# A change to a kernel

A Trainium2 kernel in Tile. Each change is traced through the code before it is run; then its result is given, and at the end why.

## The inputs

From the reference program:

~~~python
D_MODEL = 1024
BATCH = 1
SEQ = 256
DEPTH = 1
ATT_HEADS = 8
ATT_HEAD_DIM = 128
ATT_WIDTH = ATT_HEADS * ATT_HEAD_DIM
MOBA_BLOCK = 256
MOBA_TOPK = 3
Q_CHUNK = 128
ROPE_THETA = 500000.0
ROPE_DIM = ATT_HEAD_DIM // 4
GDN_HEADS = 8
GDN_KDIM = 128
GDN_VDIM = 128
GDN_KWIDTH = GDN_HEADS * GDN_KDIM
GDN_VWIDTH = GDN_HEADS * GDN_VDIM
CONV_WIDTH = 4
GDN_CHUNK = 64
EPS = 1e-6
NEG = -1e30
IN_SPLITS = [ATT_WIDTH, ATT_WIDTH, ATT_WIDTH, ATT_WIDTH,
             GDN_KWIDTH, GDN_KWIDTH, GDN_VWIDTH, GDN_VWIDTH,
             GDN_HEADS, GDN_HEADS,
             D_MODEL, D_MODEL]
IN_COLS = int(sum(IN_SPLITS))
IN_OFFSETS = [int(o) for o in np.cumsum(IN_SPLITS)[:-1]]
PLE_DIM = 256
MLA_HEADS = 8
MLA_NOPE_DIM = 64
MLA_ROPE_DIM = 32
MLA_V_DIM = 64
Q_LORA_RANK = 384
KV_LORA_RANK = 256
SB_HEADS = 8
SB_HEAD_DIM = 64
MLA_WIDTH = MLA_HEADS * MLA_V_DIM
SB_WIDTH = SB_HEADS * SB_HEAD_DIM
MIX_WIDTH = MLA_WIDTH + SB_WIDTH
ROPE_THETA_2 = 10000.0
Q_BLOCK = 128
def setup_inputs(seed=0):
    out = dict(first_inputs(seed))
    for name, value in second_inputs(seed + 1).items():
        if name != "x":
            out[name + "_2"] = value
    return out
def setup_inputs(seed=0):
    import zlib
    import numpy as np
    out = dict(_drawn_inputs(seed))
    spreads = {}
    factors = {'b_router_2': 2.797, 'b_gu_2': 8.0, 'b_dn_2': 8.0, 'g_ple_2': 22.497}
    for name, (base, spread) in spreads.items():
        noise = np.random.default_rng([zlib.crc32(name.encode()), seed]).standard_normal(out[name].shape)
        drawn = base * np.exp(spread * noise) if base else spread * noise
        out[name] = __import__('jax').numpy.asarray(drawn.astype(out[name].dtype))
    for name, factor in factors.items():
        out[name] = (out[name] * factor).astype(out[name].dtype)
    return out
~~~

## The kernel

This version passes the check below. Parts that the changes do not touch are left out, as marked.

~~~python
from contextlib import ExitStack
import concourse.bass as bass
import concourse.tile as tile
from concourse import mybir
from concourse._compat import with_exitstack
F32 = mybir.dt.float32
F32R = mybir.dt.float32r
I32 = mybir.dt.int32
U32 = mybir.dt.uint32
AF = mybir.ActivationFunctionType
ALU = mybir.AluOpType
AX = mybir.AxisListType
P = 128
S = 256
D = 1024
# ... lines 16 to 46 left out
    off, at = {}, 0
# ... lines 48 to 54 left out
def tile_net(ctx: ExitStack, tc: tile.TileContext, a: dict, dbg=None):
    nc = tc.nc
    V, A, G, T, SY = nc.vector, nc.scalar, nc.gpsimd, nc.tensor, nc.sync
    dbg = dbg or {}
    cst = ctx.enter_context(tc.tile_pool(name="cst", bufs=1))
    st = ctx.enter_context(tc.tile_pool(name="st", bufs=1))
    sm = ctx.enter_context(tc.tile_pool(name="sm", bufs=4))
    hres = cst.tile([P, 2, D], F32, name="hres")
    xsrc = a["x"][0].rearrange("(t p) d -> p t d", p=P)
    SY.dma_start(hres[:, 0], xsrc[:, 0])
    cuts = [0, _COFF["iota"][0], _COFF["ones"][0], _CARR.shape[1]]
    ctab = [cst.tile([P, cuts[i + 1] - cuts[i]], F32, name=f"C{i}") for i in range(2)]
    SY.dma_start(ctab[0], a["const"][:, :cuts[1]])
    def cc(k):
        o, n = _COFF[k]
        i = max(i for i in range(3) if cuts[i] <= o)
        return ctab[i][:, o - cuts[i]:o - cuts[i] + n]
    ident = cc("ident")
    RAW, HL = 3, 2
    raws = [(st, "raw", RAW)]
    parts = [(st, HL)]
# ... lines 76 to 82 stand in the diff
            for pool, name, nb in raws:
                if i < nb:
                    break
                i -= nb
# ... lines 87 to 93 stand in the diff
            raw = load(src, kc, n)
        i = count[1] % sum(n_ for _, n_ in parts)
        count[1] += 1
        pool, nb = parts[0] if i < parts[0][1] else parts[1]
        hi = pool.tile([P, 2048], F32R, name="whi", bufs=nb)
        lo = pool.tile([P, 2048], F32R, name="wlo", bufs=nb)
        m = kc * n
        split(hi[:, :m], lo[:, :m], raw[:, :m], by)
        v = lambda t: t[:, :m].rearrange("p (k n) -> p k n", k=kc)
        return v(hi), v(lo)
    def rows_piece(W, i, pool=None):
        nh, k0 = i // 2, (i % 2) * 4
        return load(W[k0 * P:(k0 + 4) * P, nh * 512:(nh + 1) * 512], 4, 512, pool)
    def proj_rows(pp, w, W, xh, xl, evac, raw=(), wide=2, name="pm"):
        pcs = []
        for i in range(4):
            r_ = raw[i] if i < len(raw) else rows_piece(W, i)
# ... lines 111 to 116 left out
                    h_ = w.tile([P, 2, 512], F32R, name="w4")
                    l_ = w.tile([P, 2, 512], F32R, name="w4")
# ... lines 119 to 130 left out
    def proj_tok_g(pp, w, xh, xl, nk, n, evac, raw=None):
        ps = [pp.tile([P, 512], F32, name="pm") for _ in range(2)]
        step = min(nk, 2048 // n)
        for k0 in range(0, nk, step):
            kc = min(step, nk - k0)
# ... lines 136 to 147 left out
    def proj_tok_first(pp, w, xh, xl, n, evac, between, raw=(None, None)):
# ... lines 149 to 152 left out
            ps = pp.tile([P, 512], F32, name="pm")
# ... lines 154 to 161 left out
    def proj_T_g(pp, w, xh, xl, nk, evac, raw=None):
        ps = [pp.tile([P, 512], F32, name="pm") for _ in range(2)]
        for k0 in range(0, nk, 4):
            hi, lo = piece(w[k0 * P:(k0 + 4) * P], 4, 512, raw and raw[k0 // 4])
            for b in range(2):
                for j in range(2):
                    ns = slice((2 * b + j) * P, (2 * b + j + 1) * P)
# ... lines 169 to 180 left out
        for _ in g:
# ... lines 182 to 186 left out
    def together(fill, gens, per=2.5):
        gens = list(gens)
        while True:
# ... lines 190 to 196 left out
            while fill is not None and (t < per or not gens):
# ... lines 198 to 202 left out
                else:
                    gens.append(r)
            if fill is None and not gens:
                return
    class Pool:
        def __init__(self, pool, **bufs):
            self.pool, self.bufs = pool, bufs
        def tile(self, shape, dt, name):
            return self.pool.tile(shape, dt, name=name, bufs=self.bufs[name])
    class Pair:
        def __init__(self, w):
            self.t = [w.tile([P, 4, S], F32R, name="w4") for _ in range(2)]
        def __getitem__(self, key):
            _, c, sl = key if len(key) == 3 else (*key, slice(None))
            return self.t[c // 4][:, c % 4, sl]
# ... lines 218 to 223 stand in the diff
        def __getitem__(self, key):
            return self.p[(key[0], key[1] + self.c0) + tuple(key[2:])]
    def rsqrt(ss, n, scale, eps, name):
        t = sm.tile([P, 16], F32, name="rs_t")
        r = sm.tile([P, 16], F32, name=name)
        V.tensor_scalar(t[:, :n], ss, scale, eps, ALU.mult, ALU.add)
        G.tensor_tensor(r[:, :n], t[:, :n], cc("nhalf")[:, :n], ALU.pow)
        return r
    def transpose(out, in_):
        k = in_.shape[0]
        T.transpose(out, in_, ident[:k, :k])
# ... lines 235 to 238 left out
    def split(hi, lo, src, by=None):
        A.copy(hi, src)
        (by or V).tensor_tensor(lo, src, hi.bitcast(F32), ALU.subtract)
# ... lines 242 to 250 left out
    def norm_T(wk, pm, x, gname, xh, xl, tiles=(0, 1)):
# ... lines 252 to 254 left out
            u = us[t] = wk.tile([P, D], F32, name="w4")
# ... lines 256 to 260 left out
                ps = pm.tile([P, 4, P], F32, name="pm")
# ... lines 262 to 267 left out
    def softmax_T(wk, pm, heads, qT, kT, scale, normalise, res):
        rsum = sm.tile([P, 2, 4], F32, name="sf_r")
        p1 = wk.tile([P, 4, 256], F32, name="w4")
        p0 = wk.tile([P, 4, 256], F32, name="w4")
# ... lines 272 to 278 left out
                ps = pm.tile([P, per, kn], F32, name="pm")
# ... lines 280 to 293 left out
        PT = []
        dst = [wk.tile([P, 4, P], F32, name="w2") for _ in range(3)]
        for i, (pr, k0) in enumerate(((p0, 0), (p1, 0), (p1, P))):
            ps = pm.tile([P, 4, P], F32, name="pm")
# ... lines 298 to 310 left out
    keep = Pool(ctx.enter_context(tc.tile_pool(name="keep", bufs=1)), w4=4)
    ORDER = "01kstvo"
    cp = ctx.enter_context(ExitStack())
    pp = cp.enter_context(tc.tile_pool(name="pp", bufs=4, space=bass.MemoryType.PSUM))
    with ExitStack() as c1:
        wk = c1.enter_context(tc.tile_pool(name="wk", bufs=1))
        pm = c1.enter_context(tc.tile_pool(name="ps", bufs=4, space=bass.MemoryType.PSUM))
# ... lines 318 to 321 left out
        ps = pm.tile([P, P], F32, name="pm")
        transpose(ps[:, :8], v0)
        V.tensor_copy(vT[:, :8], ps[:, :8])
        xh = Pair(w)
        xl = Pair(w)
        norm_T(w, pm, x, "pre_norm_w", xh, xl)
        ctab.append(wk.tile([P, cuts[3] - cuts[2]], F32, name="C2"))
# ... lines 329 to 332 left out
        rows = [("conv_w", 96), ("gdn_norm_w", 1), ("g_cq_2", 3), ("g_ckv_2", 2),
                ("g_out_mla_2", 4), ("g_out_sb_2", 4), ("g_attn_2", 8), ("g_ple_2", 8)]
        vr = wk.tile([P, P], F32, name="vrow1")
        at = 0
        for n, k in rows:
            voff[n] = 8 + at
            src = a[n]
            src = src.rearrange("o t (c p) -> (o t c) p", p=P) if n == "conv_w" else src.rearrange("o (c p) -> (o c) p", p=P)
            SY.dma_start(vr[at:at + k], src)
            at += k
        ps = pm.tile([P, P], F32, name="pm")
# ... lines 344 to 390 left out
            ps = pp.tile([16, 256], F32, name="pm")
# ... lines 392 to 399 left out
            ps = pm.tile([P, 2, 16], F32, name="pm")
# ... lines 401 to 415 left out
            ps = pm.tile([P, 4, 8], F32, name="pm")
# ... lines 417 to 426 left out
        def conv_half(hh, res):
            for i in range(3):
                cv = w.tile([P, 4, S], F32, name="w4")
                def ev(b, ps, i=i, cv=cv):
# ... lines 431 to 452 left out
            ps = pm.tile([P, 4, P], F32, name="pm")
# ... lines 454 to 458 left out
        def gdn_half(hh, cq, ck, cv):
            hs = slice(hh * 4, hh * 4 + 4)
            KQ = [w.tile([P, 4, 2, P], F32, name="w4") for _ in range(2)]
            KT = w.tile([P, 4, S], F32, name="w4")
            vb = w.tile([P, 2, 4, P], F32, name="w4")
            kdec = w.tile([P, 4, P], F32, name="w2")
            MT, QK, TT, Ts = [], [], [], []
            for t in range(2):
                ts = slice(t * P, (t + 1) * P)
                dm = w.tile([P, 4, P], F32, name="w2")
                gl = w.tile([P, 4, P], F32, name="w2")
# ... lines 470 to 499 left out
                mq = w.tile([P, 4, 2, P], F32, name="w4")
                for b in range(2):
                    ps = pm.tile([P, 2, 2, P], F32, name="pm")
# ... lines 503 to 518 left out
            for li, s in enumerate(LEVELS):
                ev = [Ts[t].rearrange("p h (b o s) -> p h b o s", o=2, s=s)[:, :, :, 0] for t in range(2)]
                ys, pss = [], []
                for t in range(2):
                    ps = pm.tile([P, 4, 64], F32, name="pm")
# ... lines 524 to 531 left out
                        ps = pm.tile([P, 4, 64], F32, name="pm")
# ... lines 533 to 537 left out
                    ps = pm.tile([P, 4, 64], F32, name="pm")
# ... lines 539 to 556 left out
            o = w.tile([P, 2, 4, P], F32, name="w4")
# ... lines 558 to 573 left out
            oT = w.tile([P, 4, S], F32, name="w4")
# ... lines 575 to 587 left out
        def attn_proj(hh, tok):
            for i, nm in enumerate("qkv"):
                z = w.tile([P, 2, 4, P], F32, name="w4")
                def ev(t, ps, z=z, nm=nm):
# ... lines 592 to 599 left out
        def attn_half(hh, tok):
            qk = {}
            for nm in "qk":
                d = w.tile([P, 4, S], F32, name="w4")
# ... lines 604 to 610 left out
            PT, _ = res[0]
            oT = w.tile([P, 4, S], F32, name="w4")
# ... lines 613 to 617 left out
            ps = pm.tile([P, 4, P], F32, name="pm")
# ... lines 619 to 623 left out
        def z_half(base, hh, res):
            sz = w.tile([P, 4, S], F32, name="w4")
            def ev(b, ps):
# ... lines 627 to 631 left out
        def gate_half(br, hh, res):
            gt = w.tile([P, 4, S], F32, name="w4")
            def ev(b, ps):
# ... lines 635 to 639 left out
        def fill():
            c0, c1_, t0, t1 = [], [], {}, {}
# ... lines 642 to 661 left out
        mg = [w.tile([P, 4, S], F32, name="w4") for _ in range(2)]
        for br, (sz, wn) in enumerate(((sza, "w_branch_a"), (szb, "w_branch_b"))):
            oh = Pair(w)
# ... lines 665 to 667 left out
            for hh in range(2):
                def ev(b, ps, br=br, hh=hh):
# ... lines 670 to 683 left out
        pnw = w.tile([P, D], F32, name="w4")
        SY.dma_start(pnw, a["post_norm_w"].broadcast_to([P, D]))
        oo = [w.tile([P, D], F32, name="w4") for _ in range(2)]
        ssq = sm.tile([P, 2, 2], F32, name="po_ss")
        def ev(t, nh, ps):
# ... lines 689 to 701 left out
        xh = Pair(keep)
        xl = Pair(keep)
# ... lines 704 to 708 left out
        cq = w.tile([P, 2, 384], F32, name="w4")
        ckv = w.tile([P, 2, 288], F32, name="w4")
# ... lines 711 to 713 left out
        qtok = [w.tile([P, 8, 96], F32, name="w4") for _ in range(2)]
        ktok = [w.tile([P, 8, 96], F32, name="w4") for _ in range(2)]
        vm = w.tile([P, 2, 8, 64], F32, name="w4")
        om = w.tile([P, 2, 8, 64], F32, name="w4")
        osb = w.tile([P, 2, 8, 64], F32, name="w4")
# ... lines 719 to 731 left out
                ps = pm.tile([P, 4, P], F32, name="pm")
# ... lines 733 to 738 left out
        def lora(g):
            def ev(t, ps):
# ... lines 741 to 751 left out
            qT = w.tile([P, 4, S], F32, name="w4")
            kT = w.tile([P, 4, S], F32, name="w4")
            for src, dst in ((qtok, qT), (ktok, kT)):
                for t in range(2):
                    ps = pm.tile([P, 4, P], F32, name="pm")
# ... lines 757 to 764 left out
                ps = pm.tile([P, 4, 64], F32, name="pm")
# ... lines 766 to 773 left out
        def stick(g, qsT, ksT):
            sp0 = w.tile([P, 4, S], F32, name="w4")
            sp1 = w.tile([P, 4, P], F32, name="w2")
            ls0 = w.tile([P, 4, S], F32, name="w4")
            ls1 = w.tile([P, 4, P], F32, name="w2")
            zs = []
            for par in range(2):
                rs = slice(64 * par, 64 * par + 64)
                hs = slice(2 * par, 2 * par + 2)
                z0 = pm.tile([P, 2, S], F32, name="pm")
                z1 = pm.tile([P, 2, P], F32, name="pm")
# ... lines 785 to 805 left out
                ps = pm.tile([P, 2, S], F32, name="pm")
# ... lines 807 to 811 left out
            ps = pm.tile([P, 4, P], F32, name="pm")
# ... lines 813 to 819 left out
            for t in range(2):
                ps = pm.tile([P, 4, 64], F32, name="pm")
                for j in range(4):
                    hs = slice((4 * g + j) * 64, (4 * g + j) * 64 + 64)
# ... lines 824 to 829 left out
        wo, pcs, acc, turned, ready, vs = [], [], [], [], [], []
# ... lines 831 to 838 left out
            ps = pm.tile([P, 4, P], F32, name="pm")
# ... lines 840 to 853 left out
        def out_first():
# ... lines 855 to 861 left out
            acc.extend(pp.tile([P, 512], F32, name="pm") for _ in range(4))
# ... lines 863 to 872 left out
            qsT = w.tile([P, 4, S], F32, name="w4")
            ksT = w.tile([P, 4, S], F32, name="w4")
# ... lines 875 to 885 left out
                    v_ = w.tile([P, 2, 512], F32, name="w4")
# ... lines 887 to 905 left out
    raws += [(raw2, "raw", RAW2), (raw2, "whi", 2), (raw2, "wlo", 2), (st, "whi", HL), (st, "wlo", HL)]
    parts.append((raw2, 2))
    NE = 32
    NJ = 15
    wgu = a["w_gu_2"].rearrange("o e d f -> (o e d) f")
    wdn = a["w_dn_2"].rearrange("o e d f -> (o e d) f")
    def pieces(units):
        for i in range(len(units) + 1):
            if i < len(units):
# ... lines 915 to 931 stand in the diff
            if not r:
                r.append(nc.values_load(ap, engines=[mybir.EngineType.SP], min_val=0, max_val=NE - 1) * D)
            return r[0]
        return row
    with ExitStack() as c3:
        kp = c3.enter_context(tc.tile_pool(name="kp", bufs=1))
        vm_ = kp.tile([P, 2, NE], F32, name="vm_")
        gate = kp.tile([P, 2, NE], F32, name="gate")
        sel = kp.tile([P, 2, NE], F32, name="sel")
        selp = kp.tile([P, 2, NE], F32, name="selp")
        ov = kp.tile([P, NE], F32, name="ov")
        st0 = kp.tile([P, NE], F32, name="st0")
        ce = kp.tile([P, NE], F32, name="ce")
        cnt = kp.tile([P, NE], F32, name="cnt")
        vo = kp.tile([P, 2], F32, name="vo")
        eidi = kp.tile([P, NE], I32, name="eidi")
        vp = kp.tile([P, 2, NE], F32, name="vp")
        gp = kp.tile([P, 2, NE], F32, name="gp")
        o0 = kp.tile([P, NE], F32, name="o0")
        novi = kp.tile([P, 1], I32, name="novi")
        bguT = kp.tile([P, NE, 16], F32, name="bguT")
# ... lines 953 to 958 left out
        def place(i):
            col = lambda x, y: lambda t: (x if i < NS else y)[:, t, i:i + 1]
            bias = lambda: bguT[:, i]
            v = [col(vm_, vp)] + [lambda t: vo[:, t:t + 1]] * (i == DBL)
            return dict(v=v, g=col(gate, gp), bias=lambda: bguT[:, i],
                        row=(lambda: i * D) if i < NS else in_register(eidi[0:1, i:i + 1]))
        def unit(ps_, i):
            return dict(places=ps_, at=i)
        def kind(b):
            return "pair" if len(b["places"]) == 2 else "double" if len(b["places"][0]["v"]) == 2 else "single"
        def rows_of(b):
            return [(v, p["g"]) for p in b["places"] for v in p["v"]]
        with ExitStack() as c4:
            wk = c4.enter_context(tc.tile_pool(name="wk3", bufs=1))
            pm = c4.enter_context(tc.tile_pool(name="pm3", bufs=4, space=bass.MemoryType.PSUM))
            gmo = wk.tile([P, D], F32, name="gmo")
            SY.dma_start(gmo, a["g_moe_2"].broadcast_to([P, D]))
            brt = wk.tile([P, NE], F32, name="brt")
            SY.dma_start(brt, a["b_router_2"].broadcast_to([P, NE]))
            wr = wk.tile([P, 8, NE], F32, name="wr")
            SY.dma_start(wr, a["w_router_2"][0].rearrange("(k p) e -> p k e", p=P))
# ... lines 980 to 988 stand in the diff
                if len(units[-1]["places"]) == 1 and len(units) > 1 and DBL not in (i, i - 1):
                    units[-1]["places"].append(places[i])
                else:
                    units.append(unit([places[i]], i))
            order = pieces(units)
            ready = ahead(order, RAW + RAW2 + 4)
            rr, ut = [], []
            us = [wk.tile([P, D], F32, name="u", bufs=2) for _ in range(2)]
            uTs = [wk.tile([P, 8, P], F32, name="uT", bufs=2) for _ in range(2)]
            ssq = sm.tile([P, 2, 2], F32, name="po_ss")
            def turn(t, b):
                hs = slice(b * 512, b * 512 + 512)
                V.tensor_tensor(us[t][:, hs], hres[:, t, hs], gmo[:, hs], ALU.mult)
                ps = pm.tile([P, 4, P], F32, name="pm")
                for j in range(4):
                    transpose(ps[:, j], us[t][:, (4 * b + j) * P:(4 * b + j + 1) * P])
                A.copy(uTs[t][:, 4 * b:4 * b + 4], ps)
                sq = wk.tile([P, 512], F32, name="sq")
                A.activation(sq, hres[:, t, hs], AF.Square, accum_out=ssq[:, t, b:b + 1])
                if b:
                    s1 = sm.tile([P, 1], F32, name="po_s1")
                    V.tensor_tensor(s1, ssq[:, t, 0:1], ssq[:, t, 1:2], ALU.add)
                    rr.append(rsqrt(s1, 1, 1.0 / D, EPS, "n_r"))
            def choose(t):
                lg = lgs[t]
                ps = pm.tile([P, NE], F32, name="pm")
                for k in range(8):
                    T.matmul(ps, uTs[t][:, k], wr[:, k], start=k == 0, stop=k == 7)
                V.scalar_tensor_tensor(lg, ps, rr[t][:, :1], brt, ALU.mult, ALU.add)
                i8 = wk.tile([P, 8], U32, name="i8", bufs=2)
                f8 = wk.tile([P, 8], F32, name="f8", bufs=2)
                V.max(m8[t], lg)
                V.max_index(i8, m8[t], lg)
                V.tensor_copy(f8, i8)
# ... lines 1023 to 1032 stand in the diff
                for t in range(2):
                    out_part(t, nh, *rest[nh], 4)
                    o = hres[:, t, nh * 512:nh * 512 + 512]
                    V.tensor_tensor(o, o, acc[2 * t + nh], ALU.add)
                    late.append((t, nh))
                    if len(late) > 1:
                        turn(*late.pop(0))
            turn(*late.pop(0))
            if "h2" in dbg:
                SY.dma_start(dbg["h2"].rearrange("(t p) d -> p t d", p=P), hres)
# ... lines 1043 to 1045 left out
            ps = pm.tile([P, 3, NE], F32, name="pm")
# ... lines 1047 to 1054 left out
            for t in range(2):
                ut.append(keep.tile([P, D], F32, name="w4"))
                A.activation(ut[t], us[t], AF.Copy, scale=rr[t][:, :1])
        def gates():
            for t in range(2):
                nm = kp.tile([P, 1], F32, name="nm", bufs=2)
# ... lines 1061 to 1064 left out
                sg = kp.tile([P, 1], F32, name="sg", bufs=2)
# ... lines 1066 to 1085 left out
        def changes():
            V.tensor_scalar(n0, o0, -1.0, 1.0, ALU.mult, ALU.add)
            for src, dst, own in ((vm_, vp, vo), (gate, gp, None)):
                x2 = kp.tile([P, 2, NE], F32, name="x2")
                V.tensor_tensor(x2, src, bm(o0, 2), ALU.mult)
                e = kp.tile([P, 2], F32, name="e", bufs=2)
                V.tensor_reduce(e, x2, AX.X, ALU.add)
                V.tensor_tensor(dst, src, bm(n0, 2), ALU.mult)
                for t in range(2):
                    V.scalar_tensor_tensor(dst[:, t], o0, src[:, t, DBL:DBL + 1], dst[:, t], ALU.mult, ALU.add)
                V.tensor_copy(dst[:, :, DBL], e)
# ... lines 1097 to 1103 stand in the diff
            V.tensor_tensor(x3, bc(o0, 16), bm(bguT[:, DBL], NE), ALU.mult)
            V.tensor_tensor(bguT, bguT, bc(n0, 16), ALU.mult)
            V.tensor_tensor(bguT, bguT, x3, ALU.add)
            V.tensor_copy(bguT[:, DBL], e)
            yield
        def overflow():
            V.tensor_scalar(ov, cnt, 64.0, None, ALU.is_gt)
            V.tensor_tensor(st0, ov, o0, ALU.mult)
            V.scalar_tensor_tensor(ov, cnt, 128.0, ov, ALU.is_gt, ALU.add)
            V.scalar_tensor_tensor(ov, cnt, 192.0, ov, ALU.is_gt, ALU.add)
            V.tensor_tensor(ov, ov, st0, ALU.subtract)
            cs = [ce, kp.tile([P, NE], F32, name="cs")]
            V.tensor_copy(cs[1], ov)
            for i in range(5):
# ... lines 1118 to 1120 left out
                V.tensor_tensor(d_[:, n:], s_[:, n:], s_[:, :NE - n], ALU.add)
# ... lines 1122 to 1126 left out
        wk = c3.enter_context(tc.tile_pool(name="wk4", bufs=1))
        ph = c3.enter_context(tc.tile_pool(name="ph", bufs=4, space=bass.MemoryType.PSUM))
        pm = c3.enter_context(tc.tile_pool(name="pm4", bufs=4, space=bass.MemoryType.PSUM))
        def gather(b):
            vs = [v for v, _ in rows_of(b)]
            nb = len(vs)
# ... lines 1133 to 1137 left out
            n = nb * 64
            yield
            for z in range(2):
                ps = pm.tile([P, 4, P], F32, name="pm")
                for c_ in range(4):
                    ds_ = slice((4 * z + c_) * P, (4 * z + c_ + 1) * P)
                    for t in range(2):
                        T.matmul(ps[:, c_, :n], ut[t][:, ds_], dd[:, t, :nb], start=t == 0, stop=t == 1)
                A.copy(b["xs"][:, 4 * z:4 * z + 4, :n], ps[:, :, :n])
                yield
        def scatter_rows(b):
            dg = wk.tile([P, 2, 2, 64], F32, name="dg", bufs=1)
            rs = rows_of(b)
            for t in range(2):
                for i, (v, g) in enumerate(rs):
                    n = 3 - len(rs)
                    V.tensor_scalar(dg[:, t, i:i + n], bm(iota, n), v(t), g(t), ALU.is_equal, ALU.mult)
            yield
# ... lines 1156 to 1164 stand in the diff
            n = 1 if kd == "single" else 2
            m = 8 // n
            for z in range(n):
                gl = []
# ... lines 1169 to 1180 stand in the diff
                        bi = bi[:, :, :, None].broadcast_to([P, m, 2, 64])
                        V.tensor_tensor(g.rearrange("p c (e s) -> p c e s", e=2), ps.rearrange("p c (e s) -> p c e s", e=2), bi, ALU.add)
                    else:
                        V.tensor_tensor(g, ps, bc(b["places"][0]["bias"]()[:, cs], 64 * n), ALU.add)
                    if i:
                        V.tensor_scalar(g, g, 7.0, -7.0, ALU.min, ALU.max)
# ... lines 1187 to 1218 stand in the diff
            n = len(units)
            held = []
            def refill():
                while len(ready) < slots() - 1 - len(held):
                    r = ahead_or_none(order)
                    if r is None:
                        return
                    ready.append(r)
            def nxt():
                if not ready:
# ... lines 1229 to 1236 stand in the diff
                        continue
                    for i in range(2):
                        if kd == "pair":
                            c_, w_, zz = chunk, ws[i], z
                            first, last = c_ == 0, c_ == nchunks - 1
                        else:
                            c_ = chunk + i
                            w_, zz = (ws[i], z) if len(ws) == 2 else (ws[0], z + i)
                            first, last = c_ < 2, c_ >= nchunks - 2
                        T.matmul(o[64 * i:64 * i + 64], x(i, c_), w_[:, zz, sl], start=first, stop=last)
            chores = []
            def chore():
                while chores:
                    try:
                        next(chores[0])
                        return
                    except StopIteration:
                        chores.pop(0)
            def flush():
                while chores:
                    chore()
            def after(i):
                chores.extend(f(held) for f in more.get(i, ()))
            for _ in gather(units[0]):
                pass
            after(-1)
            if n > 1:
                chores.append(gather(units[1]))
            done = []
            for i in range(n + 1):
                if i < n:
                    b = units[i]
                    kd = kind(b)
                    xs = b["xs"]
                    x = lambda h, c_: xs[:, c_] if h is None else xs[:, c_, 64 * h:64 * h + 64] if kd == "pair" else xs[:, c_, :64]
                    hp = [ph.tile([P, 512], F32, name="ph") for _ in range(4)]
# ... lines 1273 to 1288 stand in the diff
                            chore()
                    chores.append(scatter_rows(b))
                if i:
                    b = units[i - 1]
                    kd = kind(b)
                    act = b["act"]
                    m = 8 // len(act)
                    half = lambda t_, c_: t_[:, c_ % m]
                    x = lambda h, c_: (half(act[c_ // m], c_) if h is None else
                                       half(act[c_ // m], c_)[:, 64 * h:64 * h + 64] if kd == "pair" else half(act[c_ // m], c_))
                    yp = [pm.tile([P, 512], F32, name="pm") for _ in range(2)]
                    for q in range(4):
# ... lines 1301 to 1335 stand in the diff
        def blocks(held):
            nov.append(nc.values_load(novi[0:1, 0:1], min_val=0, max_val=NJ))
            yield
        def further():
            every = raws[:]
            raws[:] = raws[:1]
            count[0] = 0
            with tc.If(nov[0] > 0):
                with tc.For_i(0, nov[0]) as jv:
                    ji = wk.tile([P, 2], I32, name="ji")
                    cur = wk.tile([P, 2, 2], F32, name="cur")
                    oh = wk.tile([P, NE], F32, name="oh")
                    x1 = wk.tile([P, NE], F32, name="x1")
                    bs = wk.tile([P, 2], F32, name="bs")
                    jf = wk.tile([P, 1], F32, name="jf")
                    V.tensor_copy(jf, iota16[:, bass.ds(jv, 1)])
                    V.tensor_scalar(x1, st0, jf, None, ALU.is_le)
                    V.scalar_tensor_tensor(oh, ce, jf, x1, ALU.is_gt, ALU.mult)
                    V.tensor_scalar(x1, st0, jf, -64.0, ALU.subtract, ALU.mult)
                    V.scalar_tensor_tensor(x1, o0, 64.0, x1, ALU.mult, ALU.add)
                    V.tensor_scalar(x1, x1, 65.0, None, ALU.add)
                    V.tensor_tensor(x1, x1, oh, ALU.mult)
                    V.tensor_reduce(bs[:, 0:1], x1, AX.X, ALU.add)
                    V.tensor_tensor(x1, oh, iota32, ALU.mult)
                    V.tensor_reduce(bs[:, 1:2], x1, AX.X, ALU.add)
                    V.tensor_copy(ji, bs)
                    for t in range(2):
                        V.tensor_tensor(x1, oh, selp[:, t], ALU.mult)
                        V.tensor_reduce(cur[:, 0, t:t + 1], x1, AX.X, ALU.add)
                        V.tensor_tensor(x1, oh, gate[:, t], ALU.mult)
                        V.tensor_reduce(cur[:, 1, t:t + 1], x1, AX.X, ALU.add)
                    V.tensor_scalar(cur[:, 0], cur[:, 0], bs[:, 0:1], None, ALU.subtract)
                    ej = nc.values_load(ji[0:1, 1:2], engines=[mybir.EngineType.SP], min_val=0, max_val=NE - 1)
                    bi = bias_of(ej)
                    one = [unit([dict(row=lambda: ej * D, v=[lambda t: cur[:, 0, t:t + 1]],
                                      g=lambda t: cur[:, 1, t:t + 1], bias=lambda: bi)], 0)]
                    for _ in combine(run(one, pieces(one), [])):
                        pass
            raws[:] = every
        big = raw2, RAW2
        pv = []
        def embed(held):
            held.append(1)
            w_ = load(a["w_ple_proj_2"][0], 2, D)
            pt = wk.tile([P, 2, 256], F32, name="sw", bufs=4)
            nc.gpsimd.dma_start(pt, a["p_2"][0, 0].rearrange("(t p) d -> p t d", p=P))
            ps = pm.tile([P, 2, 2, P], F32, name="pm")
            for t in range(2):
                for k in range(2):
                    transpose(ps[:, k, t], pt[:, t, k * P:(k + 1) * P])
            pT = wk.tile([P, 2, S], F32, name="sw", bufs=4)
# ... lines 1387 to 1399 stand in the diff
        last = run(units, order, ready, {-1: first, 2: [biases], 4: [blocks], len(units) - 3: [embed]})
        if "h3" in dbg:
            SY.dma_start(dbg["h3"].rearrange("(t p) d -> p t d", p=P), hres)
            return
        count[1] = 0
        gate_w = [rows_piece(a["w_ple_gate_2"][0], i, big) for i in range(4)]
        gate_w[0] = piece(None, 4, 512, gate_w[0])
        further()
# ... lines 1408 to 1415 stand in the diff
            s1 = sm.tile([P, 1], F32, name="po_s1")
            V.tensor_tensor(s1, ssq[:, t, 0:1], ssq[:, t, 1:2], ALU.add)
            return rsqrt(s1, 1, 1.0 / D, EPS, "n_r")
        for t in range(2):
            ts = slice(t * P, (t + 1) * P)
            drain(combine(last, (t,)))
            for b in range(2):
                ps = pm.tile([P, 4, P], F32, name="pm")
                for j in range(4):
                    transpose(ps[:, j], hres[:, t, (4 * b + j) * P:(4 * b + j + 1) * P])
                uT = wk.tile([P, 4, P], F32, name="sw", bufs=4)
                V.tensor_tensor(uT, ps, bc(vecs("g_ple_2", 4 * b, 4), P), ALU.mult)
                split(xh.part(4 * b, 4, ts), xl.part(4 * b, 4, ts), uT)
            for b in range(2):
                sg = wk.tile([P, 512], F32, name="sw", bufs=4)
                A.activation(sg, hres[:, t, b * 512:b * 512 + 512], AF.Square, accum_out=ssq[:, t, b:b + 1])
            rr.append(total(t))
            for i in ((1, 2), (3,))[t]:
                gate_w[i] = piece(None, 4, 512, gate_w[i])
        ssq = sm.tile([P, 2, 2], F32, name="po_ss")
        og = {}
        def ev(t, nh, ps):
            ns = slice(nh * 512, nh * 512 + 512)
# ... lines 1439 to 1445 stand in the diff
            V.tensor_tensor(og[nh], o, gf[:, ns], ALU.mult)
            if nh == 0:
                return
            r = total(t)
            for b in range(2):
                o = og[b]
                if b:
                    V.tensor_scalar(o, o, r[:, :1], None, ALU.mult)
                else:
                    A.activation(o, o, AF.Copy, scale=r[:, :1])
                SY.dma_start(a["out"][0, t * P:(t + 1) * P, b * 512:b * 512 + 512], o)
        proj_rows(ph, None, None, xh, xl, ev, gate_w, 4, "ph")
_INS = ["x", "pre_norm_w", "w_in", "conv_w", "a_log", "dt_bias", "gdn_norm_w", "w_branch_a", "w_branch_b", "w_out",
        "post_norm_w", "p_2", "positions_2", "w_in_2", "g_attn_2", "g_cq_2", "w_uq_2", "g_ckv_2", "w_ukv_2",
        "g_out_mla_2", "g_out_sb_2", "w_o_2", "g_moe_2", "w_router_2", "b_router_2", "w_gu_2", "b_gu_2", "w_dn_2",
        "b_dn_2", "g_ple_2", "w_ple_gate_2", "w_ple_proj_2", "g_final_2"]
# ... lines 1462 to 1476 left out
~~~

## The check

Each version is built for the chip and then run in the instruction-level simulator with its race detector on. The run must end, and the outputs must be finite and agree with the reference within bounds. A version can fail by a data race, a semaphore race, a deadlock, NaN or inf, wrong values, a read of memory that it has not written, or a refusal by the build. The simulator fills memory that was never written with NaN and refuses most reads of bytes that still belong to an earlier tile. Tile gives a tile its slot at its first write; tiles of one tag take their slots in the order in which the code first writes them, while other ready work may be reordered; a deadlock over slots is found when the kernel is built.

## Change 1, to the kernel above

~~~diff
--- before.py
+++ after.py
@@ -76,7 +76,7 @@
     count = [0, 0]
     def slots():
         return sum(n_ for _, _, n_ in raws)
-    def load(src, kc, n, pool=None):
+    def load(src, kc, n, pool=None, rows="(k p) n -> p k n"):
         if pool is None:
             i = count[0] % slots()
             count[0] += 1
@@ -87,7 +87,7 @@
         else:
             (pool, nb), name = pool, "raw"
         raw = pool.tile([P, 2048], F32, name=name, bufs=nb)
-        SY.dma_start(raw[:, :kc * n].rearrange("p (k n) -> p k n", k=kc), src.rearrange("(k p) n -> p k n", p=P))
+        SY.dma_start(raw[:, :kc * n].rearrange("p (k n) -> p k n", k=kc), src.rearrange(rows, p=P))
         return raw
     def piece(src, kc, n, raw=None, by=None):
         if raw is None:
@@ -218,6 +218,14 @@
         def part(self, c0, n, sl=slice(None)):
             assert c0 // 4 == (c0 + n - 1) // 4
             return self.t[c0 // 4][:, c0 % 4:c0 % 4 + n, sl]
+    class Room:
+        def __init__(self):
+            t = st.tile([P, 2048], F32R, name="raw", bufs=RAW)
+            self.t = t.rearrange("p (c s) -> p c s", c=8)
+        def __getitem__(self, key):
+            return self.t[key]
+        def part(self, c0, n, sl=slice(None)):
+            return self.t[:, c0:c0 + n, sl]
     class View:
         def __init__(self, pair, c0):
             self.p, self.c0 = pair, c0
@@ -915,17 +923,17 @@
                 rs = [p["row"]() for p in units[i]["places"]]
                 for k in range(8):
                     for r in rs:
-                        yield wgu[bass.ds(r + k * P, P)], 1, 2 * D
+                        yield wgu[bass.ds(r + k * P, P)], 1, 2 * D, "(k p) n -> p k n"
             if i:
                 rs = [p["row"]() for p in units[i - 1]["places"]]
                 for q in range(4):
                     for r in rs:
-                        yield wdn[bass.ds(r + q * 2 * P, 2 * P)], 2, D
+                        yield wdn[bass.ds(r + q * 2 * P, 2 * P)], 2, D, "(p k) n -> p k n"
     def ahead_or_none(order):
-        for src, kc, m in order:
-            return load(src, kc, m), kc, m
+        for src, kc, m, rows in order:
+            return load(src, kc, m, None, rows), kc, m
     def ahead(order, n, pool=None):
-        return [(load(src, kc, m, pool), kc, m) for src, kc, m in (next(order) for _ in range(n))]
+        return [(load(src, kc, m, pool, rows), kc, m) for src, kc, m, rows in (next(order) for _ in range(n))]
     def in_register(ap):
         r = []
         def row():
@@ -980,9 +988,9 @@
             sums = wk.tile([P, 2, P], F32, name="sums")
             SY.dma_start(sums, a["const"][:, cuts[2]:cuts[2] + 2 * P].rearrange("p (a b) -> p a b", a=2))
             ones, ustr = sums[:, 0], sums[:, 1]
-            brs = [wk.tile([P, P], F32, name="br", bufs=4) for _ in range(4)]
-            for g in range(4):
-                SY.dma_start(brs[g], a["b_gu_2"][0].rearrange("e (c p) -> (e c) p", p=P)[g * P:(g + 1) * P])
+            brs = [wk.tile([P, 2 * P], F32, name="br", bufs=2) for _ in range(2)]
+            for g in range(2):
+                SY.dma_start(brs[g], a["b_gu_2"][0].rearrange("e (q f) -> (e q) f", f=2 * P)[g * P:(g + 1) * P])
             places = [place(i) for i in range(NE)]
             units = [unit(places[:1], 0)]
             for i in range(1, NE):
@@ -1023,10 +1031,11 @@
                 V.tensor_scalar(sel[:, t], iota32, f8[:, 0:1], None, ALU.is_equal)
                 for k in range(1, 4):
                     V.scalar_tensor_tensor(sel[:, t], iota32, f8[:, k:k + 1], sel[:, t], ALU.is_equal, ALU.add)
-            for g in range(4):
-                ps = pm.tile([P, P], F32, name="pm")
-                transpose(ps, brs[g])
-                A.copy(bguT[:, g * 8:(g + 1) * 8].rearrange("p e c -> p (e c)"), ps)
+            for g in range(2):
+                ps = pm.tile([P, 2, P], F32, name="pm")
+                for k in range(2):
+                    transpose(ps[:, k], brs[g][:, k::2])
+                A.copy(bguT[:, g * 16:(g + 1) * 16].rearrange("p e (q k) -> p k (e q)", k=2), ps)
             late = []
             rest.append(piece(None, 4, 512, wo[3]))
             for nh in range(2):
@@ -1097,7 +1106,7 @@
                 if own:
                     V.tensor_scalar(own, e, -64.0, None, ALU.add)
                 yield
-            x3 = wk.tile([P, NE, 16], F32, name="y", bufs=2)
+            x3 = wk.tile([P, NE, 16], F32, name="sw", bufs=4)
             V.tensor_tensor(x3, bguT, bc(o0, 16), ALU.mult)
             e = kp.tile([P, 16], F32, name="e16")
             V.tensor_reduce(e, x3.rearrange("p e c -> p c e"), AX.X, ALU.add)
@@ -1156,9 +1165,10 @@
             ps = pm.tile([P, 2, P], F32, name="pm")
             for t in range(2):
                 transpose(ps[:, t], dg[:, t].rearrange("p a s -> p (a s)"))
-            dgT = wk.tile([P, 2, P], F32, name="dgT", bufs=3)
-            A.copy(dgT, ps)
-            b["dg"] = dgT
+            b["oh"] = wk.tile([P, 2, P], F32R, name="ohT", bufs=3)
+            b["gs"] = wk.tile([P, 1], F32, name="gs", bufs=3)
+            V.tensor_scalar(b["oh"], ps, 0.0, None, ALU.is_gt)
+            V.tensor_reduce(b["gs"], ps.rearrange("p t k -> p (t k)"), AX.X, ALU.add)
             yield
         def activation(b):
             kd = kind(b)
@@ -1169,12 +1179,16 @@
                 for i in range(2):
                     ps = pm.tile([P, m, 64 * n], F32, name="pm")
                     for c_ in range(m):
-                        h = b["hs"][i][:, (z * m + c_) * P:(z * m + c_ + 1) * P]
+                        q, k = (z * m + c_) // 2, c_ % 2
+                        h = b["hs"][i][:, q * 2 * P + k:(q + 1) * 2 * P:2]
                         if n == 1:
                             T.matmul(ps[:, c_], h, cc("fold"), start=True, stop=True)
                         else:
                             transpose(ps[:, c_], h)
-                    g = wk.tile([P, m, 64 * n], F32, name="sw", bufs=4)
+                    gl.append(ps)
+                for i in range(2):
+                    ps = gl[i]
+                    g = gl[i] = wk.tile([P, m, 64 * n], F32, name="sw", bufs=4)
                     cs = slice(i * 8 + z * m, i * 8 + z * m + m)
                     if kd == "pair":
                         bi = bguT[:, b["at"]:b["at"] + 2, cs].rearrange("p e c -> p c e")
@@ -1187,32 +1201,37 @@
                     else:
                         V.tensor_scalar(g, g, 7.0, None, ALU.min)
                         A.activation(g, g, AF.Silu, scale=1.702)
-                    gl.append(g)
-                    yield
                 g, l = gl
                 V.scalar_tensor_tensor(g, l, 1.0, g, ALU.add, ALU.mult)
                 act = wk.tile([P, m, 64 * n], F32, name="act", bufs=4)
                 A.activation(act, g, AF.Copy, scale=1 / 1.702)
                 b["act"].append(act)
                 yield
-        def combine(bs, tiles=(0, 1)):
-            ys, dgs = [b["y"] for b in bs], [b["dg"] for b in bs]
+        def gated(b, yp):
+            b["y"] = yh, yl = [wk.tile([P, D], F32R, name=nm, bufs=1) for nm in ("yh", "yl")]
+            for n_ in range(2):
+                ns = slice(n_ * 512, n_ * 512 + 512)
+                A.activation(yh[:, ns], yp[n_], AF.Copy, scale=b["gs"])
+                V.scalar_tensor_tensor(yl[:, ns], yp[n_], b["gs"], yh[:, ns].bitcast(F32), ALU.mult, ALU.subtract)
+        def combine(b, tiles=(0, 1)):
             for t in tiles:
+                pss = [pm.tile([P, 512], F32, name="pm") for _ in range(2)]
                 for nh in range(2):
                     ns = slice(nh * 512, nh * 512 + 512)
-                    ps = pm.tile([P, 512], F32, name="pm")
-                    for i, (y, dg) in enumerate(zip(ys, dgs)):
-                        T.matmul(ps, dg[:, t], y[:, ns], start=i == 0, stop=i == len(ys) - 1)
-                    o = hres[:, t, ns]
-                    V.tensor_tensor(o, o, ps, ALU.add)
-                    yield
+                    for i, y in enumerate(b["y"]):
+                        T.matmul(pss[nh], b["oh"][:, t], y[:, ns], start=i == 0, stop=i == 1)
+                for nh in range(2):
+                    o = hres[:, t, nh * 512:nh * 512 + 512]
+                    V.tensor_tensor(o, o, pss[nh], ALU.add)
+                yield
         def bias_of(ev):
-            br = wk.tile([P, 512], F32, name="sw", bufs=4)[:16, :P]
-            SY.dma_start(br, a["b_gu_2"][0].rearrange("e (c p) -> e c p", p=P)[bass.ds(ev, 1)].rearrange("o c p -> (o c) p"))
-            ps = pm.tile([P, 16], F32, name="pm")
-            transpose(ps, br)
+            br = wk.tile([P, 512], F32, name="sw", bufs=4)[:8, :2 * P]
+            SY.dma_start(br, a["b_gu_2"][0].rearrange("e (q f) -> e q f", f=2 * P)[bass.ds(ev, 1)].rearrange("o q f -> (o q) f"))
+            ps = pm.tile([P, 2, 8], F32, name="pm")
+            for k in range(2):
+                transpose(ps[:, k], br[:, k::2])
             bi = wk.tile([P, 16], F32, name="bie")
-            V.tensor_copy(bi, ps)
+            V.tensor_copy(bi.rearrange("p (q k) -> p k q", k=2), ps)
             return bi
         def run(units, order, ready, more=None):
             more = more or {}
@@ -1229,8 +1248,9 @@
                     ready.extend(ahead(order, 1))
                 raw, kc, m = ready.pop(0)
                 return raw[:, :kc * m].rearrange("p (k n) -> p k n", k=kc)
-            def products(kd, outs, chunk, x, ws, z, nchunks):
-                for j, o in enumerate(outs):
+            def products(kd, outs, chunk, x, ws, z, nchunks, js=(0, 1)):
+                for j in js:
+                    o = outs[j]
                     sl = slice(j * 512, j * 512 + 512)
                     if kd == "double":
                         T.matmul(o, x(None, chunk), ws[0][:, z, sl], start=chunk == 0, stop=chunk == nchunks - 1)
@@ -1273,16 +1293,17 @@
                     k = 0
                     while k < 8:
                         ws = [nxt() for _ in range(1 if kd == "double" else 2)]
-                        products(kd, hp, k, x, ws, 0, 8)
+                        for j in (0, 2):
+                            products(kd, hp, k, x, ws, 0, 8, (j, j + 1))
+                            if j:
+                                refill()
+                            chore()
                         k += 2 if kd == "single" else 1
-                        refill()
-                        for _ in range(3 if kd == "single" else 2):
-                            chore()
                     flush()
                     b["act"] = []
                     b["hs"] = [wk.tile([P, D], F32, name="hs", bufs=2) for _ in range(2)]
-                    for j in range(4):
-                        A.copy(b["hs"][j // 2][:, j % 2 * 512:j % 2 * 512 + 512], hp[j])
+                    for j in (0, 2, 1, 3):
+                        (V.tensor_copy if j // 2 else A.copy)(b["hs"][j // 2][:, j % 2 * 512:j % 2 * 512 + 512], hp[j])
                     chores.append(activation(b))
                     if i == n - 1:
                         while len(b["act"]) < (1 if kd == "single" else 2):
@@ -1301,35 +1322,37 @@
                         ws = [nxt() for _ in b["places"]]
                         for z in range(0, 2, 2 if kd == "single" else 1):
                             products(kd, yp, 2 * q + z, x, ws, z, 8)
+                            chore()
                         refill()
-                        for _ in range(2):
+                        if i == n:
                             chore()
-                    b["y"] = wk.tile([P, D], F32, name="y", bufs=2)
-                    for n_ in range(2):
-                        A.copy(b["y"][:, n_ * 512:n_ * 512 + 512], yp[n_])
+                    while "gs" not in b:
+                        chore()
+                    gated(b, yp)
                     if i == n:
                         done.append(b)
                     else:
-                        chores.append(combine([b]))
+                        chores.append(combine(b))
                 if i + 2 < n:
                     chores.append(gather(units[i + 2]))
                 after(i)
             flush()
-            return done
+            return done[0]
         def biases(held):
-            bdn = wk.tile([P, D], F32, name="y", bufs=2)
-            nc.gpsimd.dma_start(bdn[:NE], a["b_dn_2"][0])
-            yield
-            gT = wk.tile([P, 2, P], F32, name="dgT", bufs=3)
+            gT = wk.tile([P, 2, P], F32, name="gT")
+            bdn = [wk.tile([P, 512], F32, name="sw", bufs=4) for _ in range(2)]
+            for nh in range(2):
+                nc.gpsimd.dma_start(bdn[nh][:NE], a["b_dn_2"][0][:, nh * 512:nh * 512 + 512])
             ps = pm.tile([P, 2, P], F32, name="pm")
             for t in range(2):
                 transpose(ps[:NE, t], gate[:, t])
             V.tensor_copy(gT[:NE], ps[:NE])
-            for t in range(2):
-                for nh in range(2):
+            yield
+            for nh in range(2):
+                for t in range(2):
                     ns = slice(nh * 512, nh * 512 + 512)
                     ps = pm.tile([P, 512], F32, name="pm")
-                    T.matmul(ps, gT[:NE, t], bdn[:NE, ns], start=True, stop=True)
+                    T.matmul(ps, gT[:NE, t], bdn[nh][:NE], start=True, stop=True)
                     V.tensor_tensor(hres[:, t, ns], hres[:, t, ns], ps, ALU.add)
                     yield
         nov = []
@@ -1387,13 +1410,13 @@
             V.tensor_copy(pT, ps.rearrange("p k t q -> p k (t q)"))
             w_ = w_[:, :2 * D].rearrange("p (k n) -> p k n", k=2)
             yield
-            pv.append(wk.tile([P, 2, D], F32, name="pv"))
+            pv.extend(keep.tile([P, D], F32, name="w4") for _ in range(2))
             for t in range(2):
                 for nh in range(2):
                     ps = pm.tile([P, 512], F32, name="pm")
                     for k in range(2):
                         T.matmul(ps, pT[:, k, t * P:(t + 1) * P], w_[:, k, nh * 512:nh * 512 + 512], start=k == 0, stop=k == 1)
-                    A.copy(pv[0][:, t, nh * 512:nh * 512 + 512], ps)
+                    A.copy(pv[t][:, nh * 512:nh * 512 + 512], ps)
                     yield
             held.pop()
         first = [lambda held, g=g: g() for g in (chosen, gates, changes, overflow)]
@@ -1408,8 +1431,8 @@
         count[1] = 1
         gf = wk.tile([P, D], F32, name="xs", bufs=2)
         SY.dma_start(gf, a["g_final_2"][None, :].broadcast_to([P, D]))
-        xh = Pair(keep)
-        xl = Pair(keep)
+        xh = Room()
+        xl = Room()
         ssq = sm.tile([P, 2, 2], F32, name="po_ss")
         rr = []
         def total(t):
@@ -1439,7 +1462,7 @@
             o = hres[:, t, ns]
             sg = wk.tile([P, 512], F32, name="sw", bufs=4)
             A.activation(sg, ps, AF.Sigmoid, scale=rr[t][:, :1])
-            V.tensor_tensor(sg, sg, pv[0][:, t, ns], ALU.mult)
+            V.tensor_tensor(sg, sg, pv[t][:, ns], ALU.mult)
             V.tensor_tensor(o, o, sg, ALU.add)
             A.activation(sg, o, AF.Square, accum_out=ssq[:, t, nh:nh + 1])
             og[nh] = wk.tile([P, D], F32, name="hs", bufs=2)[:, :512]
~~~

### Trace

1. The diff, in order.
- `load` gains `rows`, the rearrange string of the source.
- `Room`: an F32R [P,2048] tile of tag "raw" in `st`, seen as 8 chunks of 256.
- `pieces`: wdn rows become "(p k) n"; `ahead_or_none` and `ahead` unpack four fields.
- `brs`: two [128,256] tiles in place of four [128,128]; `bguT` is filled through strided transposes.
- `x3` moves from tag "y" to "sw" (bufs=4).
- `scatter_rows`: `b["oh"]` (F32R, tag ohT, bufs=3) and `b["gs"]` (tag gs, bufs=3) replace dgT.
- `activation`: `h` takes stride-2 columns, and two pm tiles are open together.
- `gated`: tags yh and yl, F32R [P,1024], bufs=1, replace "y" with bufs=2.
- `combine` takes one unit and uses two pm tiles per token tile.
- `bias_of`, `products`, the chore counts and the hs copies change; `run` returns `done[0]`.
- `biases` uses "gT" and two "sw" tiles; `embed` puts pv in two `keep` "w4" tiles; the tail uses `Room` and `pv[t]`.

2. Feature order. wdn piece q has rows 256q..256q+255, and "(p k) n" puts row 256q+2p+k at partition p, index k. `activation` at chunk 2q+k reads `h = ...[:, q * 2 * P + k:(q + 1) * 2 * P:2]`, so column p is feature 256q+2p+k. First chunk (q=0,k=0): 0,2,..,254. Chunk 5 (q=2,k=1): 513,515,..,767. Last chunk (q=3,k=1): 769,..,1023. For n=2, z=1, m=4 the chunks are 4..7, giving q=2..3. The down product at `2 * q + z` uses act chunk 2q+z and `ws[0][:, z, sl]`, and a single uses chunks 2q and 2q+1 with z+i. These agree.

3. Biases. "(e q) f" has 32*8=256 rows of 256; group g holds 16 experts. Transposing `brs[g][:, k::2]` puts feature 2p+k of row q at partition p, and the copy writes it to chunk 2q+k of expert 16g+e. Gate chunks are 0..7 and up chunks 8..15, matching `cs = slice(i * 8 + z * m, ...)`. `bias_of` makes the same map for [8,256]: output [128,2,8] viewed through "p (q k) -> p k q". All sixteen columns of bie are written.

4. The one-hot and gate. dg holds gate where iota equals v, and zero elsewhere. After the transposes, partition = slot, free = t and token. Is `is_gt` 0 the same as selected? Each slot has at most one token, so the sum over both t is its gate. For a single unit n=3-1=2 duplicates the slots in both halves, and the two half sums of chunks are added by the matmul. y scaled by gs then gathered by 1.0 equals the old product, given positive gates; the gate arithmetic of `gates` is in left-out lines. The V reads take one PSUM tensor each. The matmul operands are both F32R and yh+yl keeps the precision.

5. PSUM slots in pm4 (bufs=4). During the down phase yp holds two. `activation` first writes two, reads both and releases them without a yield in between; `combine` also needs two; `gather`, `scatter_rows` and `biases` need one. Chores run head first until exhausted, so the peak is four. `ph` is unchanged at four.

6. Tag "sw". `activation` holds two at a time, `biases` two across yields but it stays at the head of the chores until it ends, `embed` two, x3 one. Each fits in four.

7. `keep` "w4" has four slots. The phase-two `xh`, `xl` Pairs used all four and end with that phase; ut takes two and pv two. The tail's Pairs are gone and `Room` takes two "raw" slots of `st`, where RAW is 3. `gate_w` loads are placed in `big`, that is raw2, so they do not occupy `st` raw. After `further` the `st` raw slots hold only pieces that its products have consumed. Closed.

8. The wait loop `while "gs" not in b: chore()`. For unit n-1 scatter_rows is appended in trip n-1 and is reached after earlier chores; "gs" becomes a key in its second stage. For `one` in `further` likewise. It ends.

9. Slots of yh and yl in the main run. Trip i=1 calls `gated(units[0])`, which first writes yh and yl, then appends `combine(b)`. Trip 2 runs `flush()` after its gate products and before the down phase, so combine of unit 0 has been emitted before `gated(units[1])`. A middle trip is the same. In trip n the previous combine was flushed in `flush()`? Trip n has no gate phase (`if i < n`). Combine of unit n-2 was appended in trip n-1 and is then a chore in trip n.

10. Is that one emitted before `gated(units[n-1])`? In trip n-1 the chores already held scatter_rows(b) of unit n-1 (appended before the down phase) and combine came after it. So `while "gs" not in b` alone need not reach combine. But trip n calls `chore()` after each z and, for `i == n`, again per q: at least 8 calls (4 when single gives 1+1 per q). The queue left is at most the remains of activation and scatter_rows, then combine's two yields, before any `after` chores. The forced `while len(b["act"])` loop has already drained most of activation. Enough calls exist, so this one is likely emitted in time.

11. Who reads the last unit's yh and yl? At i == n the code does `done.append(b)` and no combine; `return done[0]` hands it to `last`. The tail order is: `last = run(...)`, then the gate_w loads, then `further()`, and only afterwards `drain(combine(last, (t,)))`. The printed lines between `further()` and that loop (`count[1] = 1`, gf, the two `Room`s, ssq, `total`) contain no read of `last["y"]`.

12. What does `further()` write? Inside the If and For_i it calls `run(one, pieces(one), [])`, n=1: trip 1 calls `gated`, whose `wk.tile([P, D], F32R, name=nm, bufs=1) for nm in ("yh", "yl")` asks wk4 for the same two tags. Before, "y" had bufs=2: `last` held one slot and the loop's unit the other. Now there is one slot, held by `last` until the combine behind the loop. Could the reads be moved ahead of the loop? `combine(last)` also adds to hres and is emitted after the block, and an If block is scheduled as a unit. The loop's first write of yh waits for a release that comes after the loop, and `combine(last)` writes "pm" tiles whose first writes come after those of the block, so it waits for the block.

13. Does the If being untaken at run time help? The slot is allocated at scheduling, whether or not `nov[0] > 0`. ohT and gs have three slots, so they do not block; yh blocks first.

14. Forecast: layout, biases and PSUM close by steps 2 to 5. The certain fault is the cycle over the single yh/yl slot between `last` and the unit in `further`, met when the kernel is scheduled, ahead of any numeric result. A deadlock over slots found by the build is expected.

Verdict before the run: it deadlocks (chance of passing: 4 in 100).

### Result

The version deadlocked.

~~~text
DeadlockException: Deadlock detected!
Tile yh_10530 (needed by I-10328, BassTileConditionalBlock from kernel.py::1366) is waiting for a slot of tag 'yh' (without tag= or offset=, a tile's tag is its name) of pool 'wk4' (bufs=1); all of that tag's slots are held by yh_10310.
If the tiles on a line above must be live at the same time, raise bufs= for their tag or give some of them another tag.
  line 1496, in kernel: with tile.TileContext(nc) as tc:
~~~

## Trying a fix

Steps 11 and 12 found it: `yh_10530`, needed by conditional block `I-10328`, waits for the one 'yh' slot of 'wk4', held by `yh_10310`, the y of `last`. `yl` has the same cycle. A repair can give the loop's pair its own room; an idle `raw2` "whi" slot costs no space.

~~~diff
--- before.py
+++ after.py
@@ -1209,5 +1209,10 @@
                 yield
         def gated(b, yp):
-            b["y"] = yh, yl = [wk.tile([P, D], F32R, name=nm, bufs=1) for nm in ("yh", "yl")]
+            if "spare" in b:
+                t_ = raw2.tile([P, 2 * D], F32R, name="whi", bufs=2)
+                yh, yl = t_[:, :D], t_[:, D:]
+            else:
+                yh, yl = [wk.tile([P, D], F32R, name=nm, bufs=1) for nm in ("yh", "yl")]
+            b["y"] = yh, yl
             for n_ in range(2):
                 ns = slice(n_ * 512, n_ * 512 + 512)
@@ -1393,4 +1398,5 @@
                     one = [unit([dict(row=lambda: ej * D, v=[lambda t: cur[:, 0, t:t + 1]],
                                       g=lambda t: cur[:, 1, t:t + 1], bias=lambda: bi)], 0)]
+                    one[0]["spare"] = True
                     for _ in combine(run(one, pieces(one), [])):
                         pass
~~~

In `further` the loads use only `st` "raw", and `gate_w` sits in `raw2` "raw", so both "whi" slots of `raw2` should be idle; the loop's `combine` releases its one before the tail's pieces. The 2048 columns hold both halves and no pool grows, so the block no longer waits for `last`. The risks are values that the deadlock hid, above all gates that are not positive, or a left-out holder of `raw2`. Passing is likely. Chance of passing: 82 in 100.

The patched version passed the check.

The run confirms that the cycle is gone and that the left-out lines admit the patch; nothing was run on a chip. The patch cures the fault for the check, and adds no tile space. It gives up no part of the change, but ties the loop's pair to a `raw2` "whi" slot staying idle there. The forecast's "`gate_w` sits in `raw2` "raw"" is false for `gate_w[0]`: `piece(None, 4, 512, gate_w[0])` had moved it to "whi" and "wlo" of `st`.

## Why change 1 failed

The rule that decides the case: a conditional block is scheduled as a unit, so a slot that its code needs must not belong to a tile whose last read is written behind the block and cannot be moved ahead of it. That follows from the message, which names the block itself as the waiting side. Before the change, "y" had bufs=2, so `last` and the loop's unit had a slot each.

On a chip. The build stops while the instructions are being ordered, so no program exists and nothing reaches a chip.

The trace in hindsight. The forecast was right, with the right cause. Steps 11 and 12 decided it: `last` is read only behind `further()`, which asks for the same single slot.

Step 10 is false in its parenthesis, "4 when single gives 1+1 per q"; its "at least 8 calls" is right. With `chore()` once per z and once more per q at `i == n`, four q give 4*(2+1)=12 calls, or 4*(1+1)=8 for a single. It ends in "likely", so it did not close the doubt about combine of unit n-2; the patched version has the same loop and passed.

Step 7 rested partly on left-out lines about the earlier uses of `keep`; the patched version keeps `Room` and the pv tiles unchanged. The message settles step 12 and agrees with step 13: the conditional block itself needs the slot.

To carry over. When a change leaves a tag with fewer slots, look for tiles of that tag that are still to be read after a conditional block, and check that the tag has enough slots for them together with the tiles that the code inside the block writes.
